# A change to a kernel

A Trainium2 kernel in Tile. Each change is traced through the code before it is run; then its result is given, and at the end why.

## The inputs

From the reference program:

~~~python
D_MODEL = 1024
BATCH = 1
SEQ = 256
DEPTH = 2
CHUNK = 64
Q_BLOCK = 128
D_FF = 2816
NORM_EPS = 1e-6
A_HEADS = 4
A_QK_DIM = 64
A_V_DIM = 2 * A_QK_DIM
A_WIDTH = A_HEADS * A_V_DIM
A_COLS = 3 * A_WIDTH
B_HEAD_DIM = 64
B_WIDTH = D_MODEL - A_WIDTH
B_HEADS = B_WIDTH // B_HEAD_DIM
B_DECAY_RANK = 64
B_A_RANK = 64
B_GATE_RANK = 128
B_VRES_RANK = 32
B_LN_EPS = 64e-5
B_COLS = 3 * B_WIDTH + B_DECAY_RANK + B_A_RANK + B_GATE_RANK
B_SPLITS = [B_WIDTH, 2 * B_WIDTH, 3 * B_WIDTH, 3 * B_WIDTH + B_DECAY_RANK,
            3 * B_WIDTH + B_DECAY_RANK + B_A_RANK]
EVEN_IN = A_COLS + B_COLS
C_HEADS = 4
C_QK_DIM = D_MODEL // C_HEADS
C_V_DIM = 2 * C_QK_DIM
C_QK_WIDTH = C_HEADS * C_QK_DIM
C_V_WIDTH = C_HEADS * C_V_DIM
ODD_IN = 2 * C_QK_WIDTH + 2 * C_V_WIDTH
N_EVEN = (DEPTH + 1) // 2
N_ODD = DEPTH // 2
kernel_name = 'hybrid_diffattn_rwkv7_retention_macaron'
~~~

The reference program's inputs, by name, type and shape:

~~~text
x: float32 [1, 256, 1024]
norms: float32 [2, 6, 1024]
ffn_wgu: float32 [2, 2, 1024, 5632]
ffn_wd: float32 [2, 2, 2816, 1024]
even_w_in: float32 [1, 1024, 3328]
even_w_out: float32 [1, 1024, 1024]
diff_lam: float32 [1, 4, 64]
diff_subln: float32 [1, 128]
rwkv_mu: float32 [1, 1792]
rwkv_vec: float32 [1, 7, 512]
rwkv_w_up: float32 [1, 64, 512]
rwkv_a_up: float32 [1, 64, 512]
rwkv_g_up: float32 [1, 128, 512]
rwkv_v0: float32 [0, 512]
rwkv_v_down: float32 [0, 512, 32]
rwkv_v_up: float32 [0, 32, 512]
odd_w_in: float32 [1, 1024, 6144]
odd_w_out: float32 [1, 2048, 1024]
~~~

## The kernel

This version passes the check below. Parts that the changes do not touch are left out, as marked.

~~~python
import math
from contextlib import ExitStack
import numpy as np
import concourse.bass as bass
import concourse.tile as tile
from concourse import mybir
F32 = mybir.dt.float32
F32R = mybir.dt.float32r
BF16 = mybir.dt.bfloat16
AF = mybir.ActivationFunctionType
ALU = mybir.AluOpType
AX = mybir.AxisListType
PSUM = bass.MemoryType.PSUM
P = 128
D = 1024
SEQ = 256
NFF = 2816
NCH = NFF // 256
EPS = 1e-6
LN_EPS = 64e-5
KW = 0.5 * math.exp(-0.5)
LAM_INIT = 0.2
NW = 8
NRAW = 3
LAG = 3
LAG0 = (6, 12)
WIDE = 16
LAGS = {"even": (7, 10, 2)}
LIFT_PRE, LIFT_POST = 300, 100
X = (0, 1, 2)
SPLIT = 6
JOINT = {None: (2, 11), 0: (1, 11)}
LIFT = (200, 600, 600)
RATE = (1, 1, 1.15)
LANES = (2, 1, 0)
U_FFN, U_EVEN, U_ODD = 3 * NCH, 17, 32
EVEN_ORDER = ("k", "r", "low", "q2", "k2", "v2", "v")
PLAN = [("ffn", 0, 0), ("even", 0, 0), ("ffn", 0, 1), ("ffn", 1, 0), ("odd", 1, 0), ("ffn", 1, 1)]
SIZES = {"ffn": U_FFN, "even": U_EVEN, "odd": U_ODD}
def _columns(spec):
    at, n = {}, 0
    for name, w in spec:
        at[name] = (n, n + w)
        n += w
    return at, n
C0, C0_N = _columns([("ident", 128)])
CE, CE_N = _columns(
    [("ind", 2), ("sl", 64), ("mk", 129), ("m1", 64), ("eye", 64)]
    + [(f"m{b}", 64) for b in (2, 4, 8, 16, 32)]
    + [("smi", 128), ("last", 128), ("ucum", 129), ("dist", 256), ("nsl", 4)]
)
CO, CO_N = _columns([("dec", 4 * 2 * 128)])
PR, PR_N = _columns(
    [("r_k", 8), ("gpre", 6 * 8), ("mu_k", 4), ("mu_r", 4), ("mu_s", 3), ("k_k", 4), ("k_a", 4), ("sub", 1)]
)
def _constants():
    f = np.float32
    c0 = np.eye(P, dtype=f)
    ce = np.zeros((P, CE_N), f)
    p = np.arange(P)[:, None]
    r = p % 64
    c64 = np.arange(64)[None, :]
    c128 = np.arange(128)[None, :]
    def put(name, v):
        a, b = CE[name]
        ce[:, a:b] = v
    put("sl", c64 < r)
    put("mk", np.arange(129)[None, :] > p)
    def level(b):
        return (r // (2 * b) == c64 // (2 * b)) & (r % (2 * b) >= b) & (c64 % (2 * b) < b)
    put("m1", level(1))
    put("eye", r == c64)
    for b in (2, 4, 8, 16, 32):
        put(f"m{b}", level(b))
    put("smi", (c128 == p + 1).astype(f) - (c128 == p))
    put("last", (p == 127) & (c128 == 0))
    t = np.arange(129)[None, :] - 1
    put("ucum", ((p > 63) & (p <= t)).astype(f) - ((p > t) & (p <= 63)).astype(f))
    i = 128 + p
    j = np.arange(256)[None, :]
    put("dist", np.where(j // 64 <= i // 64, -np.abs(i - j).astype(f), f(-1e30)))
    put("ind", np.arange(2)[None, :] == p // 64)
    put("nsl", -(4.0 ** -(np.arange(4)[None, :] + 1)))
    co = np.zeros((P, 4, 2, P), np.float64)
    for h in range(4):
        lg = math.log(1.0 - 2.0 ** (-5.0 - h))
        jj, ii = np.arange(P)[:, None], np.arange(P)[None, :]
        co[:, h, 0] = np.exp(lg * (128 + ii - jj))
        co[:, h, 1] = np.where(jj // 64 <= ii // 64, np.exp(lg * np.abs(ii - jj)), 0.0)
    co = (co / 16.0).astype(f).reshape(P, CO_N)
    return c0, ce, co
def _layout(inputs):
    a = {n: np.asarray(v) for n, v in inputs.items()}
    f = np.float32
    def cols(w, k_tiles=4):
        k, n = w.shape
        return w.reshape(-1, k_tiles, P, n).transpose(0, 2, 1, 3).reshape(-1, P, k_tiles * n)
    def ffn(l, j, i):
        c0, c1 = JOINT.get(i, JOINT[None])
        w = a["ffn_wgu"][l, j]
        solo = w.reshape(2, 4, P, 2, NCH, 256).transpose(4, 0, 2, 1, 3, 5).reshape(NCH, 2, P, 2048)
        both = w.reshape(8, P, 2, NCH, 256).transpose(3, 2, 1, 0, 4).reshape(NCH, 2, P, 2048)
        gu = np.concatenate([solo[:c0], both[c0:c1], solo[c1:]])
        dn = cols(a["ffn_wd"][l, j], 2)
        out = []
        for c in range(NCH):
            out += [gu[c, 0], gu[c, 1]]
            if c:
                out.append(dn[c - 1])
        return out + [dn[NCH - 1]]
    def even():
        w, out = a["even_w_in"][0], []
        b0 = 1536
        at = {"k": b0 + 512, "r": b0, "v": b0 + 1024, "q2": 0, "k2": 512, "v2": 1024}
        for c in EVEN_ORDER:
            if c == "low":
                out += list(cols(w[:, b0 + 1536 :], 8))
            elif c in ("q2", "k2"):
                out += [cols(w[:, i : i + 256], 8)[0] for i in (at[c], at[c] + 256)]
            else:
                out += list(cols(w[:, at[c] : at[c] + 512]))
        return out + list(cols(a["even_w_out"][0], 2))
    def odd():
        w, out = a["odd_w_in"][0], []
        wo = list(cols(a["odd_w_out"][0], 2))
        def ch(c):
            return list(cols(w[:, c : c + 512]))
        def head(c):
            return list(cols(w[:, c : c + 256], 8))
        for h in range(4):
            out += ch(2048 + h * 512) + ch(4096 + h * 512)
            if h:
                out += wo[2 * h - 2 : 2 * h]
            else:
                for c in range(0, 1024, 512):
                    out += head(c) + head(c + 256) + head(c + 1024) + head(c + 1280)
        return out + wo[6:8]
    units = []
    for i, (kind, l, j) in enumerate(PLAN):
        units += ffn(l, j, i) if kind == "ffn" else even() if kind == "even" else odd()
    wts = np.ascontiguousarray(np.stack(units))
    par = np.zeros((P, PR_N), f)
    def put(name, v):
        s, e = PR[name]
        par[: v.shape[0], s:e] = v
    nm = a["norms"]
    put("gpre", nm[:, 0::2].reshape(6, 8, P).transpose(2, 0, 1).reshape(P, 48))
    mu = a["rwkv_mu"][0]
    put("mu_r", mu[0:512].reshape(4, P).T)
    put("mu_k", mu[512:1024].reshape(4, P).T)
    s, _ = PR["mu_s"]
    par[:64, s] = mu[1536:1600]
    par[:64, s + 1] = mu[1600:1664]
    par[:, s + 2] = mu[1664:1792]
    w0, a0, k_k, k_a, r_k, ln_w, ln_b = a["rwkv_vec"][0]
    put("k_k", k_k.reshape(4, P).T)
    put("k_a", k_a.reshape(4, P).T)
    s, _ = PR["r_k"]
    for t in range(4):
        for h in range(2):
            par[h * 64 : h * 64 + 64, s + 2 * t + h] = r_k[t * P + h * 64 : t * P + h * 64 + 64]
    put("sub", a["diff_subln"][0][:, None])
    rows = np.concatenate([nm[:, 1::2].reshape(-1), mu[1024:1536], ln_w, ln_b, a["diff_lam"][0].reshape(-1)])
    ups = np.zeros((P, 3, 512), f)
    ups[:64, 0] = a["rwkv_w_up"][0]
    ups[64, 0] = w0
    ups[:64, 1] = a["rwkv_a_up"][0]
    ups[64, 1] = a0
    ups[:, 2] = a["rwkv_g_up"][0]
    c0, ce, co = _constants()
    return {
        "x": np.ascontiguousarray(a["x"].reshape(SEQ, D)),
        "wts": wts,
        "rows": np.ascontiguousarray(rows),
        "ups": ups,
        "c0": np.concatenate([c0, par], 1),
        "ce": ce,
        "co": co,
    }
R_GPOST, R_MUV, R_LNW, R_LNB, R_LAM = 0, 6144, 6656, 7168, 7680
class Trunk:
    def __init__(self, ctx, tc, io, out, plan):
        self.tc, self.nc, self.io, self.out, self.plan = tc, tc.nc, io, out, plan
        nc = self.nc
        pool = lambda *a, **k: ctx.enter_context(tc.tile_pool(*a, **k))
        self.sb = pool(name="sb", bufs=1)
        self.raw_p = pool(name="raw", bufs=NRAW)
        self.w_p = pool(name="wsp", bufs=NW)
        self.ps_p = pool(name="ps", bufs=2, space=PSUM)
        self.mix = None
        c0 = self.sb.tile([P, P + PR_N], F32, name="c0")
        self.ident, self.par = c0[:, :P], c0[:, P:]
        self.mhalf = self.sb.tile([P, 8], F32, name="mhalf")
        self.x = [self.sb.tile([P, D], F32, name=f"x{b}") for b in range(2)]
        nc.scalar.dma_start(out=c0, in_=io["c0"])
        self.ahead = {X[0]: [(0, 0)], X[1]: [(0, 1)], X[2]: [(1, 0), (1, 1)]}
        nc.vector.memset(self.mhalf, -0.5)
        self.xp = self.sb.tile([P, 8, 2, 2, P], F32R, name="xp")
        self.xh, self.xl = self.xp[:, :, 0], self.xp[:, :, 1]
        self.rsb = self.sb.tile([P, 2, P], F32, name="rsb")
        self.joint = {}
        self.gp = {}
        self.n_units = sum(SIZES[s[0]] for s in plan)
        self.pos = [0, 0]
        self.raws, self.split, self.n_dma, self.n_split = {}, {}, 0, 0
    def col(self, name, i=0, rows=P):
        s = PR[name][0] + i
        return self.par[:rows, s : s + 1]
    def t2(self, name, n=512):
        t = self.sb.tile([P, 516], F32, tag="t2", name=name, bufs=5)
        return t if n > 512 else t[:, :n]
    def hx(self, b):
        return self.sb.tile([P, 512], F32R, tag=f"hx{b}", name="hx", bufs=2)
    def small(self, n, name, bufs=4):
        return self.sb.tile([P, n], F32, tag=name, name=name, bufs=bufs)
    def ps(self, tag, name="ps"):
        return self.ps_p.tile([P, 512], F32, tag=tag, name=name)
    def tp(self, name="tp"):
        return self.ps("tp", name)
    def row(self, tile_ap, start, n, queue=None):
        i = (queue or self.nc.gpsimd).dma_start(
            out=tile_ap, in_=self.io["rows"][start : start + n].partition_broadcast(P)
        )
        if queue is self.nc.sync:
            self.tc.keep_in_program_order(i)
    def load(self, t, name):
        self.tc.keep_in_program_order(self.nc.sync.dma_start(out=t, in_=self.io[name]))
    def pump(self):
        nc = self.nc
        lim = min(2 * self.n_units, 2 * min(self.pos) + NW)
        while self.n_split < lim:
            while self.n_dma < min(2 * self.n_units, self.n_split + NRAW):
                i = self.n_dma
                for b, q in self.ahead.pop(i, ()):
                    c = slice(q * 512, q * 512 + 512)
                    nc.sync.dma_start(out=self.x[b][:, c], in_=self.io["x"][b * P : (b + 1) * P, c])
                r = self.raw_p.tile([P, 1024], F32, tag="raw", name="raw")
                self.tc.keep_in_program_order(
                    nc.sync.dma_start(out=r, in_=self.io["wts"][i // 2][:, (i % 2) * 1024 : (i % 2) * 1024 + 1024])
                )
                self.raws[i] = r
                self.n_dma += 1
            i = self.n_split
            r = self.raws.pop(i)
            h = self.w_p.tile([P, 1024], F32R, tag="wh", name="wh")
            l = self.w_p.tile([P, 1024], F32R, tag="wl", name="wl")
            n = 512 if i < SPLIT else 1024
            for c in range(0, 1024, n):
                c = slice(c, c + n)
                nc.scalar.copy(out=h[:, c], in_=r[:, c])
                nc.vector.tensor_tensor(out=l[:, c], in0=r[:, c], in1=h[:, c].bitcast(F32), op=ALU.subtract)
            self.split.setdefault(i // 2, []).append((h, l))
            self.n_split += 1
    def proj(self, ps, u, first, last, xT, width=512):
        w = self.split[u]
        xh, xl = xT
        n = 2048 // width
        k0 = 0 if first else 8 - n
        mm = self.nc.tensor.matmul
        for i in range(n):
            h, l = w[2 * i // n]
            c = slice(i % (n // 2) * width, (i % (n // 2) + 1) * width)
            kt = k0 + i
            mm(ps[:, :width], lhsT=xh[:, kt, :], rhs=h[:, c], start=first and i == 0, stop=False)
            mm(ps[:, :width], lhsT=xh[:, kt, :], rhs=l[:, c], start=False, stop=False)
            mm(ps[:, :width], lhsT=xl[:, kt, :], rhs=h[:, c], start=False, stop=last and i == n - 1)
    def outp(self, acc, u, hT, first, last):
        w = self.split[u]
        hh, hl = hT
        mm = self.nc.tensor.matmul
        for n in range(2):
            for t in range(2):
                wh, wl = w[t]
                c = slice(n * 512, n * 512 + 512)
                mm(acc[n], lhsT=hh[:, t], rhs=wh[:, c], start=first and t == 0, stop=False)
                mm(acc[n], lhsT=hh[:, t], rhs=wl[:, c], start=False, stop=False)
                mm(acc[n], lhsT=hl[:, t], rhs=wh[:, c], start=False, stop=last and t == 1)
    def proj_features(self, ps, u):
        w, xh, xl = self.split[u], self.xh, self.xl
        mm = self.nc.tensor.matmul
        for t in range(2):
            o = ps[:, t * 256 : t * 256 + 256]
            for kt in range(8):
                h, l = w[kt // 4]
                c = slice(kt % 4 * 256 + t * P, kt % 4 * 256 + t * P + P)
                mm(o, lhsT=h[:, c], rhs=xh[:, kt], start=kt == 0, stop=False)
                mm(o, lhsT=h[:, c], rhs=xl[:, kt], start=False, stop=False)
                mm(o, lhsT=l[:, c], rhs=xh[:, kt], start=False, stop=kt == 7)
    def proj_parts(self, u, t):
        ps = self.ps("mm")
        w = self.split[u]
        mm = self.nc.tensor.matmul
        for kt in range(8):
            h, l = w[kt // 4]
            c = slice(kt % 4 * 256 + t * P, kt % 4 * 256 + t * P + P)
            both = self.xp[:, kt].rearrange("p a b t -> p (a b t)")
            mm(ps, lhsT=h[:, c], rhs=both, start=kt == 0, stop=False)
            mm(ps[:, :256], lhsT=l[:, c], rhs=both[:, :256], start=False, stop=kt == 7)
        return ps
    def joined(self, u, out):
        for t in range(2):
            ps = self.proj_parts(u, t)
            o = out[:, t * 256 : t * 256 + 256]
            self.nc.scalar.copy(out=o, in_=ps[:, 256:])
            self.nc.vector.tensor_tensor(out=o, in0=ps[:, :256], in1=o, op=ALU.add)
    def turn(self, b, src, g=None):
        nc = self.nc
        tp = self.tp()
        for t in range(2):
            nc.tensor.transpose(tp[:, t * P : (t + 1) * P], src[:, t], self.ident)
        t = self.hx(b)
        hh, hl = t[:, :256], t[:, 256:]
        if g is None:
            nc.scalar.copy(out=hh, in_=tp[:, :256])
            nc.vector.tensor_tensor(out=hl, in0=tp[:, :256], in1=hh.bitcast(F32), op=ALU.subtract)
        else:
            nc.scalar.mul(out=hh, in_=tp[:, :256], mul=g)
            nc.vector.scalar_tensor_tensor(
                out=hl, in0=tp[:, :256], scalar=g, in1=hh.bitcast(F32), op0=ALU.mult, op1=ALU.subtract
            )
        return [v.rearrange("p (a t) -> p a t", a=2) for v in (hh, hl)]
    def power(self, v, eps, n=1, name="rs"):
        s = self.small(n, "pw_in")
        r = self.small(n, name, bufs=6)
        self.nc.vector.tensor_scalar(out=s, in0=v, scalar1=eps, scalar2=None, op0=ALU.add)
        self.nc.gpsimd.tensor_tensor(out=r, in0=s, in1=self.mhalf[:, :n], op=ALU.pow)
        return r
    def power2(self, v, eps, name):
        s = self.small(1, "ssv")
        r = self.small(1, name)
        self.nc.vector.scalar_tensor_tensor(
            out=s, in0=v[:, 0:1], scalar=eps, in1=v[:, 1:2], op0=ALU.add, op1=ALU.add
        )
        self.nc.gpsimd.tensor_tensor(out=r, in0=s, in1=self.mhalf[:, :1], op=ALU.pow)
        return r
    def sumsq(self, v, scale, out):
        junk = self.sb.tile([P, 512], BF16, tag="junk", name="junk")
        self.nc.scalar.activation(out=junk[:, : v.shape[1]], in_=v, func=AF.Square, scale=scale, accum_out=out)
    def pre(self, b, gi):
        with self.tc.high_priority(LIFT_PRE):
            return self.pre_(b, gi)
    def pre_(self, b, gi):
        nc, x = self.nc, self.x[b]
        xh, xl = self.xh[:, :, b], self.xl[:, :, b]
        for q in range(2):
            tp = self.tp()
            for i in range(4):
                kt = q * 4 + i
                nc.tensor.transpose(tp[:, i * P : (i + 1) * P], x[:, kt * P : (kt + 1) * P], self.ident)
            for i in range(4):
                kt = q * 4 + i
                g = self.col("gpre", gi * 8 + kt)
                t = tp[:, i * P : (i + 1) * P]
                nc.scalar.mul(out=xh[:, kt, :], in_=t, mul=g)
                nc.vector.scalar_tensor_tensor(
                    out=xl[:, kt, :], in0=t, scalar=g, in1=xh[:, kt, :].bitcast(F32), op0=ALU.mult, op1=ALU.subtract
                )
        return xh, xl
    def rstd(self, b):
        ss = self.small(2, "ss2")
        for q in range(2):
            self.sumsq(self.x[b][:, q * 512 : q * 512 + 512], 1.0 / 32, ss[:, q : q + 1])
        return self.power2(ss, EPS, f"rs{b}")
    def spread(self, b, rs):
        rw = self.t2("rw")[:, :P]
        self.nc.vector.tensor_copy(out=rw, in_=rs.to_broadcast([P, P]))
        tp = self.tp()[:, :P]
        self.nc.tensor.matmul(tp, lhsT=rw, rhs=self.ident, start=True, stop=True)
        self.nc.scalar.copy(out=self.rsb[:, b], in_=tp)
    def gpost(self, i):
        if i not in self.gp:
            t = self.sb.tile([P, D], F32, tag="gpost", name="gpost")
            self.row(t, R_GPOST + i * D, D, self.nc.sync)
            self.gp = {i: t}
        return self.gp[i]
    def post(self, b, acc, gi, half, rs=None):
        with self.tc.high_priority(LIFT_POST):
            self.post_(b, acc, gi, half, rs)
    def post_(self, b, acc, gi, half, rs):
        nc, x = self.nc, self.x[b]
        s = 2.0 if half else 1.0
        gp = self.gpost(gi)
        ss = self.small(2, "ss2")
        yg = []
        for q in range(2):
            self.sumsq(acc[q], rs[1] if rs else s / 32, ss[:, q : q + 1])
            y, g = self.t2("yg"), gp[:, q * 512 : q * 512 + 512]
            if rs:
                nc.vector.scalar_tensor_tensor(out=y, in0=acc[q], scalar=rs[0], in1=g, op0=ALU.mult, op1=ALU.mult)
            else:
                nc.vector.tensor_tensor(out=y, in0=acc[q], in1=g, op=ALU.mult)
            yg.append(y)
        rs = self.power2(ss, EPS * s * s, "rsp")
        for q in range(2):
            c = slice(q * 512, q * 512 + 512)
            nc.vector.scalar_tensor_tensor(
                out=x[:, c], in0=yg[q], scalar=rs[:, 0:1], in1=x[:, c], op0=ALU.mult, op1=ALU.add
            )
    def ffn(self, b, u, l, j):
        nc = self.nc
        gi = l * 3 + 2 * j
        J = self.joint.setdefault(u, {})
        c0, c1 = J["range"] = JOINT.get(self.plan_at(u), JOINT[None])
        xT, rs = self.pre(b, gi), None
        acc = None
        hT, h = {}, {}
        def turn(c):
            hT[c] = self.turn(b, h.pop(c).rearrange("p (a t) -> p a t", a=2))
        for c in range(NCH + 1):
            if c == 3:
                self.gpost(gi)
            if c < NCH and not c0 <= c < c1:
                ps = self.ps("mm")
                self.proj(ps, u, True, False, xT)
                u += 1
                if rs is None:
                    rs = self.rstd(b)
                    rq = self.small(1, f"rq{b}")
                    nc.vector.tensor_scalar(out=rq, in0=rs, scalar1=2.0 / 32, scalar2=None, op0=ALU.mult)
                    if c0 < c1:
                        self.spread(b, rs)
                        J[b] = True
                yield
                if c - 1 in h:
                    turn(c - 1)
                self.proj(ps, u, False, True, xT)
                u += 1
# ... lines 428 to 432 left out
            elif c < NCH:
                if b == 0:
                    while 1 not in J:
                        yield "wait"
                    gate = self.t2("gate")
# ... lines 438 to 455 left out
                yield
            if not c:
                continue
            d = c - 1
            if ("h", d) in J:
                hT[d] = [v[:, :, b] for v in J["h", d]]
            if acc is None:
                acc = [self.ps(f"ac{b}") for _ in range(2)]
            self.outp(acc, u, hT.pop(d), d == 0, c == NCH)
            u += 1
            if c == NCH - 1 and c in h:
# ... lines 467 to 470 left out
    def plan_at(self, u):
        n = 0
        for i, s in enumerate(self.plan):
            if n == u:
                return i
            n += SIZES[s[0]]
    def odd(self, b, u, l, j):
# ... lines 478 to 481 left out
        if "dec" not in S:
            t = mx.tile([P, 4, 2, P], F32, name="dec")
# ... lines 484 to 486 left out
        sT = mx.tile([P, 4, 1 + b, P], F32, name=f"sT{b}")
        acc = None
        ms, hT = {}, {}
        def chunk():
            nonlocal u, rs
            ps = self.ps("mm")
            self.proj(ps, u, True, False, xT)
            u += 1
            if rs is None:
                rs = self.rstd(b)
            yield ps
            self.proj(ps, u, False, True, xT)
            u += 1
            yield ps
        def value(h, ps):
            v = mx.tile([P, 512], F32, tag=f"v{b}", name="v", bufs=3 - b)
            nc.scalar.mul(out=v, in_=ps, mul=rs2[:, 0:1])
            S[f"v{b}{h}"] = v
        def gate(h, ps):
            m = mx.tile([P, 512], F32, tag=f"m{b}", name="m", bufs=2)
            nc.scalar.activation(out=m, in_=ps, func=AF.Silu, scale=rs[:, 0:1])
            ms[h] = m
        def mixed(h):
            yp = self.tp("yp")
            for kb in range(b + 1):
                nc.tensor.matmul(yp, lhsT=sT[:, h, kb, :], rhs=S[f"v{kb}{h}"], start=kb == 0, stop=kb == b)
            ss = self.small(1, "ssv")
            self.sumsq(yp, rq[:, 0:1], ss)
            ry = self.power(ss, EPS, name="r4")
            y = mx.tile([P, 512], F32, tag=f"y{b}", name="y")
            nc.vector.tensor_scalar(
                out=y, in0=yp, scalar1=ry[:, 0:1], scalar2=rs[:, 0:1], op0=ALU.mult, op1=ALU.mult
            )
            return y
        def times(h, y):
            nc.vector.tensor_tensor(out=ms[h], in0=ms[h], in1=y, op=ALU.mult)
        def turn(h, i):
            hT[h, i] = self.turn(b, ms[h].rearrange("p (a t) -> p a t", t=P)[:, 2 * i : 2 * i + 2])
        def out(h):
            nonlocal u, acc
            if acc is None:
                acc = [self.ps(f"ac{b}") for _ in range(2)]
            for i in range(2):
                self.outp(acc, u, hT.pop((h, i)), h == 0 and i == 0, h == 3 and i == 1)
                u += 1
                if h == 2:
                    turn(3, i)
                if h == 3 and i == 1:
                    self.post(b, acc, gi, False)
                yield
# ... lines 537 to 546 left out
        for c in range(2):
            for n in "qk":
                for h in (2 * c, 2 * c + 1):
                    if b == 0:
                        while "in1" not in S:
                            yield "wait"
                        t = mx.tile([P, 2, 2, P], F32, tag=n, name=n, bufs=4)
# ... lines 554 to 588 left out
    def even(self, b, u, l, j):
        nc, mx, io = self.nc, self.mix, self.io
        gi = l * 3 + 1
        xT, rs = self.pre(b, gi), None
        self.gpost(gi)
        S = self.shared
        if not S:
            self.even_setup()
        mm, V = nc.tensor.matmul, nc.vector
        ce = lambda name: S["ce"][:, CE[name][0] : CE[name][1]]
        T2 = self.t2
        def scaled(ps, t):
            nc.scalar.mul(out=t, in_=ps, mul=rs[:, 0:1])
            return t
        def transposes(z, n):
            tp = self.tp()
            for i in range(n):
                nc.tensor.transpose(tp[:, i * P : (i + 1) * P], z[:, i * P : (i + 1) * P], self.ident)
            return tp
        def last_cols(parts):
            at = 0
            while at < len(parts):
                r, to = parts[at][0].shape[0], at
                while to < len(parts) and parts[to][0].shape[0] == r:
                    to += 1
                yield r, slice(at, to)
                at = to
        def shifted(parts, name):
            zm = T2("zm", 516).rearrange("p (a t) -> p a t", a=4)
            if b:
                first = S[f"last_{name}"]
            else:
                last = S[f"last_{name}"] = mx.tile([P, 4], F32, name=f"last_{name}")
# ... lines 622 to 624 left out
            if b:
                V.tensor_copy(out=zm[:, :n, 0], in_=first[:, :n])
            else:
                V.memset(zm[:, :n, 0], 0.0)
            for src, mu, omu, dst, i in parts:
# ... lines 630 to 633 left out
                )
            if not b:
                for r, c in last_cols(parts):
                    V.tensor_copy(out=last[:r, c], in_=zm[:r, c, P])
        om = S["om"]
        def feature(ps, name, mu, om_at):
            z = scaled(ps, T2("z"))
            tp = transposes(z, 4)
            d = mx.tile([P, 4, P], F32, tag=f"f{name}", name=f"f{name}")
            shifted(
                [
                    (tp[:, i * P : (i + 1) * P], self.col(mu, i), om[:, om_at + i : om_at + i + 1], d[:, i], i)
                    for i in range(4)
                ],
                name,
            )
            return d
# ... lines 651 to 653 left out
        def low_rank(ps):
# ... lines 655 to 671 left out
            sxg = mx.tile([P, P], F32, tag=f"sxg{b}", name="sxg")
# ... lines 673 to 676 left out
            th = mx.tile([P, 512], F32, tag="th", name="th")
# ... lines 678 to 682 left out
            ta = mx.tile([P, 4, P], F32, tag="ta", name="ta")
            nc.scalar.activation(out=ta.rearrange("p a b -> p (a b)"), in_=pa, func=AF.Tanh, scale=0.5)
            F = self.rwkv_features(b, done["k"], done["r"], th, ta)
            S[f"core{b}"] = self.spawn(2 * b, self.rwkv(b, F, sxg))
        def value(ps):
# ... lines 688 to 690 left out
            pv = self.tp("pv")
            mm(pv, lhsT=ce("smi"), rhs=zv, start=True, stop=not b)
            if b:
                mm(pv, lhsT=ce("last")[96:], rhs=ups[96:, 0], start=False, stop=True)
            else:
                nc.scalar.copy(out=ups[96:, 0], in_=zv[96:])
            v = mx.tile([P, 512], F32, tag=f"rv{b}", name="rv")
            V.tensor_tensor(out=v, in0=pv, in1=z, op=ALU.add)
            S[f"v{b}"] = v
        def keys(i, ps):
            rsb = self.rsb.rearrange("p b t -> p (b t)")[:, None, :].to_broadcast([P, 2, 256])
            V.tensor_tensor(
                out=kT[:, 2 * i : 2 * i + 2], in0=ps.rearrange("p (a t) -> p a t", a=2), in1=rsb, op=ALU.mult
            )
        def queries(i, ps):
            if i == 0:
                for n in range(2):
                    S[f"qT{n}"] = self.hx(n).bitcast(F32).rearrange("p (a t) -> p a t", a=4)
            p = ps.rearrange("p (a b t) -> p a b t", a=2, b=2)
            for h in (2 * i, 2 * i + 1):
                for n in range(2):
                    nc.scalar.mul(out=S[f"qT{n}"][:, h], in_=p[:, h % 2, n], mul=0.125 * 4.0 ** (h + 1))
        def values(ps):
            av = mx.tile([P, 512], F32, tag=f"av{b}", name="av")
            scaled(ps, av)
            S[f"av{b}"] = av
# ... lines 717 to 722 left out
        for c in EVEN_ORDER:
            if c in ("q2", "k2"):
                for i in range(2):
                    if b == 0:
                        while "in1" not in S:
                            yield "wait"
                        ps = self.ps("mm")
                        self.proj_features(ps, u)
                        (queries if c == "q2" else keys)(i, ps)
                    u += 1
                    if left:
# ... lines 734 to 742 left out
            if c != "low":
                self.proj(ps, u, True, False, xT)
                u += 1
                if left:
                    left()
                if rs is None:
                    rs = self.rstd(b)
                    self.spread(b, rs)
                    S[f"in{b}"] = True
                yield
                self.proj(ps, u, False, True, xT)
            else:
                self.proj(ps, u, True, True, xT, 256)
                if left:
                    left()
            u += 1
            def left(c=c, ps=ps):
                done[c] = steps[c](ps)
# ... lines 761 to 767 left out
        def free():
            return S["core0"]["done"] if b else "through1" in S
        acc = None
        for i, job in enumerate((att, att, core, core)):
            while not job["done"] or (acc is None and not free()):
                yield "wait"
            if i == 2:
                mr = S[f"mr{b}"]
                rest = [self.turn(b, mr[:, 2 * k : 2 * k + 2]) for k in range(2)]
            hT = S.pop(f"att{b}{i}") if i < 2 else rest[i - 2]
            if acc is None:
                acc = [self.ps(("mm", "ac1")[b]) for _ in range(2)]
            self.outp(acc, u, hT, i == 0, i == 3)
# ... lines 781 to 784 left out
    def even_setup(self):
        nc, mx, S = self.nc, self.mix, self.shared
        V = nc.vector
        t = mx.tile([P, CE_N], F32, name="ce")
        self.load(t, "ce")
        S["ce"] = t
        t = mx.tile([P, 3, 512], F32, name="ups")
        self.load(t, "ups")
        S["ups"] = t
        S["muv"] = mx.tile([P, 512], F32, name="muv")
        self.row(S["muv"], R_MUV, 512, nc.sync)
        om = mx.tile([P, 20], F32, name="om")
        for name, at, n in (("mu_k", 0, 4), ("mu_r", 4, 4), ("mu_s", 8, 3)):
# ... lines 798 to 807 left out
        S["akT"] = mx.tile([P, 4, 2 * P], F32, name="akT")
        sub = mx.tile([P, 1], F32, name="sub")
        V.tensor_scalar(out=sub, in0=self.col("sub"), scalar1=1.0 - LAM_INIT, scalar2=None, op0=ALU.mult)
        S["sub"] = sub
        lv = self.t2("lv")[:, :256]
        self.row(lv, R_LAM, 256, nc.sync)
        pr = self.t2("lp")[:, :128]
        l2 = self.small(2, "l2", 1)
# ... lines 816 to 821 left out
        nl = mx.tile([P, 1], F32, name="nl")
# ... lines 823 to 826 left out
    def attention(self, b, qT, kT, rs):
# ... lines 828 to 835 left out
        for h0 in range(0, 4, H):
            heads = range(h0, h0 + H)
            sp = [self.tp("sp").rearrange("p (h k) -> p h k", h=H) for _ in range(2)]
            for i, h in enumerate(heads):
                for m in range(2):
                    r = slice(m * 64, m * 64 + 64)
                    mm(sp[m][:, i], lhsT=qT[r, h, :], rhs=kT[r, h, :n], start=True, stop=True)
            s = mx.tile([P, 2, H, n], F32, tag="s", name="s")
# ... lines 844 to 867 left out
            yield
            while f"av{b}" not in S:
                yield
            tp = self.tp()
# ... lines 872 to 875 left out
            pT = mx.tile([P, H, b + 1, P], F32, tag="pT", name="pT")
# ... lines 877 to 893 left out
    def rwkv_features(self, b, fk, fr, th, ta):
# ... lines 895 to 898 left out
        ar = mx.tile([P, 4, 2, P], F32, tag=f"ar{b}", name="ar")
        be = mx.tile([P, 4, P], F32, tag=f"be{b}", name="be")
        ka = mx.tile([P, 4, P], F32, tag=f"ka{b}", name="ka")
        ends = mx.tile([P, 2, 4], F32, tag=f"ends{b}", name="ends")
        nd = mx.tile([P, 8], F32, tag=f"nd{b}", name="nd")
        bon = mx.tile([P, 8], F32, tag=f"bon{b}", name="bon")
        for g in range(2):
            T = slice(2 * g, 2 * g + 2)
# ... lines 907 to 910 left out
            w = mx.tile([P, 2, 2, P + 1], F32, tag="w", name="w")
# ... lines 912 to 945 left out
    def rwkv(self, b, F, sxg):
# ... lines 947 to 950 left out
        if b == 0:
            work = mx.tile([P, 5, 8, 64], F32, tag="work", name="work")
            ln, nt, xx, yy, pp = (work[:, i] for i in range(5))
        else:
            ln, nt, xx, yy, pp = (mx.tile([P, 8, 64], F32, tag=t, name="work") for t in ("th", "ta", "fk", "fr", "w"))
# ... lines 956 to 958 left out
        bc = lambda ap: ap[:, :, None].to_broadcast([ap.shape[0], ap.shape[1], 64])
        lo, hi = slice(0, 64), slice(64, 128)
        halves = (lo, hi)
        vh = lambda h: S[f"v{b}"][:, h * 64 : h * 64 + 64]
# ... lines 963 to 979 left out
        V.transpose(out=yy, in_=xx)
        yield
        groups = (slice(0, 4), slice(4, 8))
        for b2 in (2, 4, 8, 16, 32):
            p1 = [h8(ac("p1")[:, :256]) for _ in groups]
            for g, T in enumerate(groups):
                for h in range(4):
                    for c in halves:
                        mm(p1[g][c, h], lhsT=nt[c, 4 * g + h], rhs=xx[c, 4 * g + h], start=True, stop=True)
            p2 = []
            for g, T in enumerate(groups):
                V.tensor_tensor(out=pp[:, T], in0=p1[g], in1=m8(f"m{b2}", 4), op=ALU.mult)
                p2.append(h8(ac("p2")[:, :256]))
                for h in range(4):
                    for c in halves:
                        mm(p2[g][c, h], lhsT=pp[c, 4 * g + h], rhs=yy[c, 4 * g + h], start=True, stop=True)
            for g, T in enumerate(groups):
                V.tensor_tensor(out=yy[:, T], in0=p2[g], in1=yy[:, T], op=ALU.add)
                if b2 < 32:
                    V.transpose(out=xx[:, T], in_=yy[:, T])
            yield
        def masked(p, mask):
            t = mx.tile([P, 4, P], F32, tag=f"gram{b}", name="gram", bufs=3 - b)
            V.tensor_tensor(out=t, in0=p, in1=mask[:, None, :].to_broadcast([P, 4, P]), op=ALU.mult)
            return t
        p = pair("pm", P)
        for h, r, i in heads:
            mm(p[h % 2][:, i], lhsT=ka[r, i], rhs=ar[r, i, 0], start=True, stop=True)
        mt = [masked(q, ce("mk")[:, :P]) for q in p]
        nf = pp[lo]
        po = pair("po", 64)
        for h, r, i in heads:
            mm(po[h % 2][lo, i], lhsT=be[r, i, lo], rhs=ar[r, i, 0, hi], start=True, stop=True)
        for q in range(2):
            A.copy(out=nf[:, q::2], in_=po[q][lo])
        yield
        while f"v{b}" not in S:
            yield
        s0 = xx
        if b:
            G.memset(s0, 0.0)
            while "st" not in S:
                yield
            sc = self.small(4, "sc", 2)
            V.tensor_tensor(out=sc, in0=S["ends0"][:, 1], in1=ends[:, 0], op=ALU.mult)
            for q, r in enumerate(halves):
                V.tensor_tensor(out=s0[r, q::2], in0=S["st"][r], in1=bc(sc[r]), op=ALU.mult)
        R, Z = nt, ln
        pr = h8(ac("pr"))
        for c in halves:
            for h, _, i in heads:
                mm(pr[c, h], lhsT=mt[h % 2][:, i, c], rhs=vh(h), start=True, stop=c == lo and not b)
                if b:
                    mm(pr[c, h], lhsT=ar[:, i, 0, c], rhs=s0[:, h], start=False, stop=c == lo)
                if c == hi:
                    mm(pr[c, h], lhsT=nf[:, h], rhs=Z[lo, h], start=False, stop=True)
            V.tensor_tensor(out=R[c], in0=pr[c], in1=bc(nd[c]), op=ALU.mult)
            yield
            pz = h8(ac("pz"))
            for h, _, _ in heads:
                mm(pz[c, h], lhsT=yy[c, h], rhs=R[c, h], start=True, stop=True)
            A.copy(out=Z[c], in_=pz[c])
            yield
        if not b:
            st = mx.tile([P, 4, 64], F32, tag="st", name="st")
            bt = []
            for src in (be, ka):
                pt = ac("pt")
                for i in range(4):
                    nc.tensor.transpose(pt[:, i * P : i * P + P], src[:, i], self.ident)
                t = mx.tile([P, 4, P], F32, tag=f"gram{b}", name="bt", bufs=3 - b)
                A.copy(out=t.rearrange("p a b -> p (a b)"), in_=pt)
                bt.append(t)
            pst = h8(ac("pst")[:, :256])
            for h, r, i in heads:
                mm(pst[r, i], lhsT=bt[0][:, i, r], rhs=Z[:, h], start=True, stop=False)
                mm(pst[r, i], lhsT=bt[1][:, i, r], rhs=vh(h), start=False, stop=True)
            A.copy(out=st, in_=pst)
            S["st"], S["ends0"] = st, ends
            yield
        yc, bv, sq = nt, yy, pp
        for g, T in enumerate(groups):
            p = pair("pk", P)
            for n, src in enumerate((ka, be)):
                for h, r, i in heads[T]:
                    mm(p[h % 2][:, 2 * n + i - 2 * g], lhsT=src[r, i], rhs=ar[r, i, 1], start=True, stop=True)
            gt = [masked(q, ce("mk")[:, 1:]) for q in p]
            py = h8(ac("py")[:, :256])
            for h, _, i in heads[T]:
                o = py[:, h - 4 * g]
                mm(o, lhsT=gt[h % 2][:, i - 2 * g], rhs=vh(h), start=True, stop=False)
                if b:
                    mm(o, lhsT=ar[:, i, 1], rhs=s0[:, h], start=False, stop=False)
                mm(o, lhsT=gt[h % 2][:, 2 + i - 2 * g], rhs=Z[:, h], start=False, stop=True)
            A.copy(out=yc[:, T], in_=py)
            yield
        lw, lb = self.t2("lnw"), self.t2("lnb")
        self.row(lw, R_LNW, 512)
        self.row(lb, R_LNB, 512)
        G.tensor_tensor(out=bv, in0=h8(S[f"v{b}"]), in1=bc(bon), op=ALU.mult)
        G.tensor_tensor(out=bv, in0=bv, in1=h8(lb), op=ALU.add)
        mean = self.small(8, "mean", 2)
        V.tensor_reduce(out=mean, in_=yc, axis=AX.X, op=ALU.add)
        V.tensor_scalar(out=mean, in0=mean, scalar1=1.0 / 64, scalar2=None, op0=ALU.mult)
        V.tensor_tensor(out=yc, in0=yc, in1=bc(mean), op=ALU.subtract)
        A.activation(out=sq, in_=yc, func=AF.Square, scale=0.125)
        var = self.small(8, "var", 2)
        V.tensor_reduce(out=var, in_=sq, axis=AX.X, op=ALU.add)
        r8 = self.power(var, LN_EPS, 8, "r8")
        V.tensor_tensor(out=yc, in0=yc, in1=bc(r8), op=ALU.mult)
        V.tensor_tensor(out=yc, in0=yc, in1=h8(lw), op=ALU.mult)
        V.tensor_tensor(out=yc, in0=yc, in1=bv, op=ALU.add)
        pg = ac("pg")
        mm(pg, lhsT=sxg, rhs=S["ups"][:, 2], start=True, stop=True)
        V.tensor_tensor(out=yc, in0=h8(pg), in1=yc, op=ALU.mult)
        S[f"mr{b}"] = yc.rearrange("p (a h) c -> p a (h c)", a=4)
        yield
    def block(self, b):
        u = 0
        for kind, l, j in self.plan:
            yield from getattr(self, kind)(b, u, l, j)
            u += SIZES[kind]
        for q, e in enumerate((self.nc.sync, self.nc.scalar)):
            c = slice(q * 512, q * 512 + 512)
            e.dma_start(out=self.out[b * P : (b + 1) * P, c], in_=self.x[b][:, c])
    def spawn(self, lane, gen):
        job = {"gen": gen, "done": False}
        self.lanes[lane].append(job)
        return job
    def step_lanes(self):
        for i in LANES:
            lane = self.lanes[i]
            self.credit[i] = min(self.credit[i] + RATE[i], 4.0) if lane else 0.0
            while lane and self.credit[i] >= 1:
                self.credit[i] -= 1
                with self.tc.high_priority(LIFT[i]):
                    if next(lane[0]["gen"], "end") == "end":
                        lane.pop(0)["done"] = True
    def run(self):
        bounds, n = {}, 0
        for s in self.plan:
            bounds[n] = s[0]
            n += SIZES[s[0]]
        ends = {n: None}
        for at in bounds:
            if at:
                ends[at] = None
        starts = list(bounds)
        n_u = n
        gens, done, pos = [self.block(0), self.block(1)], [False, False], self.pos
        self.lanes = [[], [], []]
        self.credit = [0.0] * 3
        waits = [False, False]
        after_even = {at + SIZES["even"] for at, kind in bounds.items() if kind == "even"}
        def ready(b):
            if done[b] or waits[b]:
                return False
            if b == 1:
                return pos[1] < pos[0] or done[0]
            ahead = pos[0] - pos[1]
            if pos[0] in ends and pos[0] not in after_even and ahead:
                return False
            lag = LAG
            for at, kind in bounds.items():
                if kind in LAGS and LAGS[kind][0] <= pos[0] - at < LAGS[kind][1]:
                    lag = LAGS[kind][2]
                elif at == 0 and kind == "ffn" and pos[0] < LAG0[1]:
                    lag = 1 + pos[0] // LAG0[0]
            return ahead < lag
        while not all(done):
            self.pump()
            order = (0, 1) if ready(0) else (1,) if ready(1) else ()
            if not order:
                waits = [False, False]
                order = (0, 1) if ready(0) else (1,) if ready(1) else ()
                self.step_lanes()
            b = order[0]
            if pos[b] in bounds:
                kind = bounds[pos[b]]
                if kind != "ffn" and self.mix is None:
                    self.mix_cm = self.tc.tile_pool(name=f"mix_{kind}", bufs=1)
                    self.mix = self.mix_cm.__enter__()
                    self.shared = {}
            try:
                if next(gens[b]) == "wait":
                    waits[b] = True
                    continue
                pos[b] += 1
                waits = [False, False]
                self.step_lanes()
                if self.mix is not None and b == 1 and bounds.get(pos[1], "ffn") == "ffn" and pos[1] in ends:
                    self.mix_cm.__exit__(None, None, None)
                    self.mix = None
            except StopIteration:
                done[b] = True
def trunk_body(tc, io, out, plan=PLAN):
    with ExitStack() as ctx:
        t = Trunk(ctx, tc, io, out, plan)
        t.run()
def kernel(**inputs):
    import concourse.bacc as _bacc
    from concourse.bass_utils import run_bass_kernel_spmd as _run
    arrays = {f"in_{n}_dram": v for n, v in _layout(inputs).items()}
    nc = _bacc.Bacc("TRN2", target_bir_lowering=False, num_devices=1)
    io = {
        n[3:-5]: nc.dram_tensor(n, v.shape, mybir.dt.from_np(v.dtype), kind="ExternalInput").ap()
        for n, v in arrays.items()
    }
    out = nc.dram_tensor("out_0_dram", (SEQ, D), F32, kind="ExternalOutput").ap()
    with tile.TileContext(nc) as tc:
        trunk_body(tc, io, out)
    r = _run(nc, [arrays], core_ids=[0])
    return r.results[0]["out_0_dram"].reshape(1, SEQ, D)
~~~

## The check

Each version is built for the chip and then run in the instruction-level simulator with its race detector on. The run must end, and the outputs must be finite and agree with the reference within bounds. A version can fail by a data race, a semaphore race, a deadlock, NaN or inf, wrong values, a read of memory that it has not written, or a refusal by the build. The simulator fills memory that was never written with NaN and refuses most reads of bytes that still belong to an earlier tile. Tile gives a tile its slot at its first write; tiles of one tag take their slots in the order in which the code first writes them, while other ready work may be reordered; a deadlock over slots is found when the kernel is built.

## Change 1, to the kernel above

~~~diff
--- before.py
+++ after.py
@@ -22,6 +22,7 @@
 LAM_INIT = 0.2
 NW = 8
 NRAW = 3
+NRAW0, FIRST = 16, 56
 LAG = 3
 LAG0 = (6, 12)
 WIDE = 16
@@ -188,6 +189,8 @@
         self.w_p = pool(name="wsp", bufs=NW)
         self.ps_p = pool(name="ps", bufs=2, space=PSUM)
         self.mix = None
+        self.first_cm = tc.tile_pool(name="first", bufs=NRAW0)
+        self.first_p = self.first_cm.__enter__()
         c0 = self.sb.tile([P, P + PR_N], F32, name="c0")
         self.ident, self.par = c0[:, :P], c0[:, P:]
         self.mhalf = self.sb.tile([P, 8], F32, name="mhalf")
@@ -229,12 +232,12 @@
         nc = self.nc
         lim = min(2 * self.n_units, 2 * min(self.pos) + NW)
         while self.n_split < lim:
-            while self.n_dma < min(2 * self.n_units, self.n_split + NRAW):
+            while self.n_dma < min(2 * self.n_units, self.n_split + (NRAW0 if self.n_dma < FIRST else NRAW)):
                 i = self.n_dma
                 for b, q in self.ahead.pop(i, ()):
                     c = slice(q * 512, q * 512 + 512)
                     nc.sync.dma_start(out=self.x[b][:, c], in_=self.io["x"][b * P : (b + 1) * P, c])
-                r = self.raw_p.tile([P, 1024], F32, tag="raw", name="raw")
+                r = (self.first_p if i < FIRST else self.raw_p).tile([P, 1024], F32, tag="raw", name="raw")
                 self.tc.keep_in_program_order(
                     nc.sync.dma_start(out=r, in_=self.io["wts"][i // 2][:, (i % 2) * 1024 : (i % 2) * 1024 + 1024])
                 )
@@ -1157,6 +1160,9 @@
             if pos[b] in bounds:
                 kind = bounds[pos[b]]
                 if kind != "ffn" and self.mix is None:
+                    if self.first_p is not None:
+                        self.first_cm.__exit__(None, None, None)
+                        self.first_p = None
                     self.mix_cm = self.tc.tile_pool(name=f"mix_{kind}", bufs=1)
                     self.mix = self.mix_cm.__enter__()
                     self.shared = {}
~~~

### Trace

1. The hunks in order:
   - Constants `NRAW0, FIRST = 16, 56` are added.
   - The constructor opens pool "first" with bufs=16, after sb, raw, wsp and ps.
   - `pump` lets DMA run 16 ahead of the split while `n_dma < FIRST`, else 3. Weight tiles with i < 56 come from `first_p`, the rest from `raw_p`; shape [128, 1024] F32 and tag "raw" stay.
   - `run` closes "first" just before the first mix pool opens and sets `first_p` to None.
   - No PSUM tag, matmul or explicit semaphore is touched.

2. Slots in "first". On the first pump `n_split` = 0 and `lim` = 0 + 8. The inner loop issues i = 0..15 into 16 slots. After split 0, `n_split` = 1 and i = 16 is issued. It needs the slot of tile 0, whose last readers are `nc.scalar.copy` and the vector subtract of split 0, already emitted. In general DMA i is emitted once `n_split` >= i - 15, so split i - 16 precedes it. No cycle follows from the slots.

3. The switch at 56. With i = 55 issued at `n_split` = 40, the bound becomes 40 + 3 = 43, so the inner loop stops. Does `self.raws.pop(i)` ever find nothing? At `n_split` = 41..53 the tiles up to 55 are held, and 56 is not below the bound. At 54 the bound is 57 and i = 56 is issued; at 55, i = 57. When split 56 comes, the bound is 59, so 56, 57, 58 sit in three `raw_p` slots. At 57, i = 59 reuses the slot of 56, already split. The pop always succeeds. At the end the bound is 2 * 181 = 362 as before.

4. Can the longer queue on sync block something the splits need? Split i - 16 writes wh and wl slots last held by i - 24. Since i - 16 < 2 * min(pos) + 8, i - 24 < 2 * min(pos): both blocks have passed that unit in emission. The `gpost` row also holds its program place on sync, behind the deeper DMAs, but the splits those DMAs wait on are emitted before it, and wait on earlier projections. A post that needs gpost comes later than that row. Every printed wait points backward in emission order.

5. The x loads. `ahead` has keys 0, 1, 2, popped as i passes them; all lie in the first 16 trips. They write `self.x` before the first `pre_`, which is traced after the pump. Closed by `self.ahead.pop(i, ())`.

6. When does "first" close, and is any of its tiles still to be read in code order? The first bound whose kind is not ffn is 33 (3 * 11). Block 0 at 33 is in `ends` and not in `after_even` (that is 50), so `ready(0)` is false while `ahead` is nonzero. Block 1 cannot arrive first, because `pos[1] < pos[0]` is required. So min(pos) = 33, and the `self.pump()` at the loop's top has taken `n_split` to 66 + 8 = 74. All of 0..55 are split and `raws` holds only i >= 74. The close falls after the last reader.

7. After the close, does pump ask `first_p` for a tile? `i < FIRST` is false from `n_dma` = 56 on, and `n_dma` is at least 74. The odd mix opens at 116, where `self.first_p is not None` is false, so there is no second exit. Pool nesting: "first" is the last opened and closes before mix_even opens and before the ExitStack unwinds.

8. Mix tiles can land on the bytes of "first". `self.load(t, "ce")` on sync comes after the weight DMAs in program order, and its bytes need the release of tiles whose readers are splits up to 55. Tile tracks that release as it already does from mix_even to mix_odd; the wait is on earlier instructions only.

9. Space. "first" is 16 * 4096 = 65536 bytes per partition, and never coexists with a mix pool. Printed mix_even tiles alone: ce 5152, ups 6144, muv 2048, akT 4096, work 10240, th and ta 4096, fk and fr 4096, av 4096, rv 4096, ar 8192, be 4096, ka 4096, w 2064, gram 5 * 2048 = 10240. That is 72752, already above 65536, beside the same sb, raw and wsp. The peak is therefore not raised, though tiles in the left-out lines of `ffn` are not seen; any from sb stay in sb in both phases.

10. More DMAs are in flight, up to 16. The Trainium skill warns, in its DMA page, that two in-flight DMAs sharing one semaphore can satisfy a wait early. No semaphore here is written by hand; Tile assigns each count and wait, and the change adds depth, not a new kind of access. Operands of the split are unchanged: F32 SBUF in, F32R SBUF out.

11. Weighing: no fault was found. The riskiest new access is the reuse of first's bytes by mix_even, closed by the pump before the pool switch having split all tiles below 74. The forecast is a pass, with a small residue for pool placement and the unseen lines.

Verdict before the run: it passes the check (chance of passing: 88 in 100).

### Result

The version passed the check.

## Why change 1 passed

A near version was refused by the build:

~~~text
ValueError: only gpsimd can initiate dmas that cast (dtypes that differ, or float32r to float32r), but attempted to cast in_=AP(tensor=DRamTensorHandle(name='in_wts_dram', shape=VecI64([181, 128, 2048]), dtype=dt.float32r, base_partition=0, manual_sbuf_range=None, manual_base_name=None, donated_from=None), offset=0, ap=[[2048, 128], [1, 1024]], const_val=None, runtime_checks=(), dep_tracking_offset=None) to out=AP(tensor=Tile(name='wl_74', shape=VecI64([128, 1024]), dtype=dt.float32r, base_partition=0, manual_sbuf_range=None, manual_base_name=None, donated_from=None), offset=0, ap=[[1024, 128], [1, 1024]], const_val=None, runtime_checks=(), dep_tracking_offset=None)
[cut]
~~~

From that version to this one (the hunks that bear on the fault; one other is left out):

~~~diff
--- before.py
+++ after.py
@@ -21,5 +21,7 @@
 KW = 0.5 * math.exp(-0.5)
 LAM_INIT = 0.2
-NW = 9
+NW = 8
+NRAW = 3
+NRAW0, FIRST = 16, 56
 LAG = 3
 LAG0 = (6, 12)
@@ -184,7 +186,10 @@
         pool = lambda *a, **k: ctx.enter_context(tc.tile_pool(*a, **k))
         self.sb = pool(name="sb", bufs=1)
+        self.raw_p = pool(name="raw", bufs=NRAW)
         self.w_p = pool(name="wsp", bufs=NW)
         self.ps_p = pool(name="ps", bufs=2, space=PSUM)
         self.mix = None
+        self.first_cm = tc.tile_pool(name="first", bufs=NRAW0)
+        self.first_p = self.first_cm.__enter__()
         c0 = self.sb.tile([P, P + PR_N], F32, name="c0")
         self.ident, self.par = c0[:, :P], c0[:, P:]
@@ -228,16 +233,19 @@
         lim = min(2 * self.n_units, 2 * min(self.pos) + NW)
         while self.n_split < lim:
+            while self.n_dma < min(2 * self.n_units, self.n_split + (NRAW0 if self.n_dma < FIRST else NRAW)):
+                i = self.n_dma
+                for b, q in self.ahead.pop(i, ()):
+                    c = slice(q * 512, q * 512 + 512)
+                    nc.sync.dma_start(out=self.x[b][:, c], in_=self.io["x"][b * P : (b + 1) * P, c])
+                r = (self.first_p if i < FIRST else self.raw_p).tile([P, 1024], F32, tag="raw", name="raw")
+                self.tc.keep_in_program_order(
+                    nc.sync.dma_start(out=r, in_=self.io["wts"][i // 2][:, (i % 2) * 1024 : (i % 2) * 1024 + 1024])
+                )
+                self.raws[i] = r
+                self.n_dma += 1
             i = self.n_split
-            for b, q in self.ahead.pop(i, ()):
-                c = slice(q * 512, q * 512 + 512)
-                nc.sync.dma_start(out=self.x[b][:, c], in_=self.io["x"][b * P : (b + 1) * P, c])
+            r = self.raws.pop(i)
             h = self.w_p.tile([P, 1024], F32R, tag="wh", name="wh")
             l = self.w_p.tile([P, 1024], F32R, tag="wl", name="wl")
-            r = l.bitcast(F32)
-            self.tc.keep_in_program_order(
-                nc.sync.dma_start(
-                    out=l, in_=self.io["wts"][i // 2][:, (i % 2) * 1024 : (i % 2) * 1024 + 1024].bitcast(F32R)
-                )
-            )
             n = 512 if i < SPLIT else 1024
             for c in range(0, 1024, n):
@@ -1153,4 +1161,7 @@
                 kind = bounds[pos[b]]
                 if kind != "ffn" and self.mix is None:
+                    if self.first_p is not None:
+                        self.first_cm.__exit__(None, None, None)
+                        self.first_p = None
                     self.mix_cm = self.tc.tile_pool(name=f"mix_{kind}", bufs=1)
                     self.mix = self.mix_cm.__enter__()
~~~

The place most likely to break is the handover of the memory of "first" to the mix pool. `self.first_cm.__exit__(None, None, None)` runs when `pos[b]` first meets a non-ffn bound, 33. `ready(0)` keeps block 0 there while `ahead` is nonzero, so both positions are 33. The `self.pump()` at the loop's top has then split 66 + 8 = 74 tiles and issued 76 loads. Tiles 0 to 55 have had their last readers emitted, and `raws` holds only 74 and 75, both from `raw_p`. Tile orders the later writes to those bytes behind those readers. No later load asks for the closed pool, since `i < FIRST` is false.

The near version had no raw tile. It loaded the weights straight into `l`, an F32R tile, with the source written as `.bitcast(F32R)`, on `nc.sync`. The message states the rule: "only gpsimd can initiate dmas that cast (dtypes that differ, or float32r to float32r)". The Trainium skill's DMA page agrees: a float32r destination always casts, and a cast needs SWDGE. Here `r = (self.first_p if i < FIRST else self.raw_p).tile([P, 1024], F32, tag="raw", name="raw")` keeps both pools' tiles F32, the dtype of the source, so the sync queue merely copies. ScalarE and VectorE then make the F32R halves.

The trace in hindsight. Step 6 decided it, with step 3 showing that `self.raws.pop(i)` always finds its tile across the switch at 56. Step 10 is false in "More DMAs are in flight, up to 16": before its first split the first pump emits 16 weight loads and also the four x loads from `ahead`, and of these 20 at most eight can be in flight at once, since the sync and scalar DMAs share eight completion semaphores and each DMA waits until the previous one on its semaphore has finished. Its conclusion does not depend on that count. Step 10 also looked at the split's dtypes but did not state the rule for the load itself, which the near version broke. Step 9 recounts correctly to 72752 against 65536, but its peak claim allows for unseen `ffn` lines. The pass settles the doubts on space, pool placement and slot deadlock for this build. Timing and behaviour on a chip are not run.

To carry over. When a temporary staging pool with deeper prefetch is added, check that every tile of it has had its last reader emitted before the pool closes, and that no later load asks for it. Check too that a load on the sync queue lands in a tile of the source's plain dtype, not float32r.
